# Two-layer backbone with adaptive norms, gated FFNs, convolution and grouped-query attention

A Trainium2 kernel in Tile, and a series of changes to it. Each change is traced through the code, then its result is given.

The kernel keeps activations transposed, 128 channels per partition tile, and runs an FFN, a convolution and an FFN, then an FFN, attention and an FFN. Projection weights stream through `w_prep`, which loads a `raw` tile on the SP queue and splits it into high and low parts, so `mm3` forms a product from three matmuls into PSUM. Activation does copies, bias adds, squares, sigmoids, logarithms and exponentials, while DVE does most of the remaining elementwise arithmetic and the residual updates. Modulation vectors, but for the first two, are computed by small `ada_tasks` steps that `bg` mixes into the projections, and the second group's normalisation is deferred through `pending` and `settle`. PE and SP run in program order, as DVE and Activation do during the boot; elsewhere, a few pinned instructions apart, data dependencies and tile slots order the work.

## The inputs

The reference program's inputs, by name, type and shape:

~~~text
x: float32 [1, 512, 1024]
c: float32 [1, 1024]
ctx: float32 [1, 256, 1024]
c_ctx: float32 [1024]
ada_w: float32 [2, 1024, 9216]
ada_b: float32 [2, 9216]
norm_g: float32 [2, 3, 1024]
final_g: float32 [1024]
ffn_w_in: float32 [2, 2, 1024, 5632]
ffn_w_out: float32 [2, 2, 2816, 1024]
conv_w_in: float32 [1, 1024, 3072]
conv_w: float32 [1, 3, 1024]
conv_w_out: float32 [1, 1024, 1024]
attn_w_qkv: float32 [1, 1024, 1536]
attn_q_g: float32 [1, 128]
attn_k_g: float32 [1, 128]
attn_w_o: float32 [1, 1024, 1024]
~~~

## The kernel

This version passes the check below.

~~~python
import numpy as np
from contextlib import ExitStack, contextmanager
import concourse.bass as bass
import concourse.tile as tile
from concourse import mybir
from concourse._compat import with_exitstack
from concourse.masks import make_identity
F32 = mybir.dt.float32
F32R = mybir.dt.float32r
BF16 = mybir.dt.bfloat16
AF = mybir.ActivationFunctionType
ALU = mybir.AluOpType
AX = mybir.AxisListType
PSUM = bass.MemoryType.PSUM
P = 128
D = 1024
KC = D // P
F = 2816
FC = F // P
NL = 512
NX = 256
NT = NL + NX
HEADS = 8
KVH = 2
HD = 128
EPS = 1e-6
GRID_W = 64
ROPE_THETA = 10000.0
NF = HD // 4
FFN_PARTS = (5, 5, 4, 4, 4)
CONV_PARTS = (4, 4)
ATTN_PARTS = (4, 4)
LAT, CTX = 0, 1
BOTH = ((LAT, 0, NL), (CTX, NL, NX))
HALVES = ((LAT, 0, NL // 2), (LAT, NL // 2, NL // 2))
ORDERED = {mybir.EngineType.PE, mybir.EngineType.SP}
BOOT_ORDERED = {mybir.EngineType.DVE, mybir.EngineType.Activation}
EARLY = ((0, 4), (0, 5))
VECTORS = (("cvec", 2 * KC), ("ada_b", 18 * KC), ("norm_g", 6 * KC), ("final_g", KC), ("conv_w", 3 * KC), ("attn_q_g", 2), ("attn_k_g", 2))
LN_EXP = "natural_log_exp_and_others"
@with_exitstack
def backbone(ctx: ExitStack, tc: tile.TileContext, a: dict, out: bass.AP):
    nc = tc.nc
    act, dve, pe = nc.scalar, nc.vector, nc.tensor
    const = ctx.enter_context(tc.tile_pool(name="const", bufs=1))
    xp = ctx.enter_context(tc.tile_pool(name="xp", bufs=1))
    tmp = ctx.enter_context(tc.tile_pool(name="tmp", bufs=4))
    wp = ctx.enter_context(tc.tile_pool(name="wp", bufs=3))
    def ctile(name, shape, dt=F32):
        return const.tile(shape, dt, name=name, tag=name)
    bank = {}
    @contextmanager
    def psum(**tags):
        with ExitStack() as st:
            for tag, n in tags.items():
                pool = st.enter_context(tc.tile_pool(name=f"ps{tag}", bufs=n, space=PSUM))
                for t in tag:
                    bank[t] = pool, tag
            yield
    def ptile(name, shape=(P, 512)):
        pool, tag = bank[name]
        return pool.tile(list(shape), F32, name=f"ps_{name}", tag=tag)
    packed = ctile("packed", [P, sum(n for _, n in VECTORS)])
    nc.sync.dma_start(packed, a["vectors"])
    vec, at = {}, 0
    for name, n in VECTORS:
        vec[name] = packed[:, at : at + n]
        at += n
    cvec = vec["cvec"].rearrange("p (k v) -> p k v", v=2)
    ada_b = vec["ada_b"].rearrange("p (i m k) -> p i m k", i=2, k=KC)
    norm_g = vec["norm_g"].rearrange("p (i s k) -> p i s k", i=2, k=KC)
    fin_g = vec["final_g"]
    conv_k = vec["conv_w"].rearrange("p (w k) -> p w k", k=KC)
    q_g, k_g = vec["attn_q_g"], vec["attn_k_g"]
    ones_r = ctile("ones_r", [P, P], F32R)
    dve.memset(ones_r.bitcast(F32), 1.0)
    pick = ctile("pick", [P, 2 * HEADS], F32R)
    dve.memset(pick.bitcast(F32), 0.0)
    dve.memset(pick[:, HEADS : HEADS + 1].bitcast(F32), 1.0)
    ones_f = ctile("ones_f", [P, 1])
    dve.memset(ones_f, 1.0)
    ones_b = ctile("ones_b", [P, 1], BF16)
    dve.memset(ones_b, 1.0)
    eps_t = {}
    for dim in (D, HD):
        eps_t[dim] = ctile(f"eps{dim}", [P, 1])
        dve.memset(eps_t[dim], EPS * dim / P)
    ident = ctile("ident", [P, P])
    make_identity(nc, ident)
    mods = [ctile(f"mods{i}", [P, 9, KC, 2]) for i in range(2)]
    scl = ctile("scl", [P, KC, 2])
    gat = ctile("gat", [P, KC, 2])
    stream = []
    def out_items(w, k0, npart):
        per = 4 if 4 * npart <= 2 * KC else 2
        for m0 in range(0, KC, per):
            stream.append((w[:, m0 : m0 + per, k0 : k0 + npart, :], per, npart))
    def w_list():
        for i in range(2):
            for s in range(3):
                if s == 1 and i == 0:
                    j0 = 0
                    for npart in CONV_PARTS:
                        for j in range(j0, j0 + npart):
                            stream.append((a["conv_w_in"][j][:, 0:2], 2, KC))
                            stream.append((a["conv_w_in"][j][:, 2:3], 1, KC))
                        out_items(a["conv_w_out"], j0, npart)
                        j0 += npart
                elif s == 1:
                    for t in range(6):
                        stream.append((a["attn_w_qkv"][t], 2, KC))
                    for h0 in (0, 4):
                        out_items(a["attn_w_o"], h0, 4)
                else:
                    b = 2 * i + (s // 2)
                    f0 = 0
                    for npart in FFN_PARTS:
                        for f in range(f0, f0 + npart):
                            stream.append((a["ffn_w_in"][b, f], 2, KC))
                        out_items(a["ffn_w_out"][b], f0, npart)
                        f0 += npart
    w_list()
    prepped = []
    def w_prep(n):
        src, nu, kc = stream[n]
        raw = wp.tile([P, 2 * D], F32, name=f"raw{n}", tag="raw", bufs=2)
        raw = raw[:, : nu * kc * P].rearrange("p (u k c) -> p u k c", u=nu, c=P)
        nc.sync.dma_start(raw, src)
        units, todo = [], []
        cuts = [slice(0, 4), slice(4, 8)] if n == 0 else [slice(0, kc)]
        per = KC // kc
        for u0 in range(0, nu, per):
            w = min(per, nu - u0)
            th, tl = (wp.tile([P, D], F32R, name=f"w{z}{n}_{u0}", tag="w" + z, bufs=6) for z in "hl")
            th, tl = (t[:, : w * kc * P].rearrange("p (u k c) -> p u k c", u=w, c=P) for t in (th, tl))
            units += [(th[:, u], tl[:, u]) for u in range(w)]
            todo += [(th[:, :, ks], tl[:, :, ks], raw[:, u0 : u0 + w, ks]) for ks in cuts]
        prepped.append(units)
        for t in todo[:: len(cuts)]:
            split(*t)
        return [t for n, t in enumerate(todo) if n % len(cuts)]
    nused = [0]
    def w_ahead(k):
        while len(prepped) < min(nused[0] + k, len(stream)):
            w_prep(len(prepped))
    def w_get(ahead=2):
        w_ahead(ahead)
        units = prepped[nused[0]]
        prepped[nused[0]] = None
        nused[0] += 1
        return units
    def split(dsth, dstl, src):
        act.activation(dsth, src, AF.Copy)
        dve.tensor_tensor(out=dstl, in0=src, in1=dsth.bitcast(F32), op=ALU.subtract)
    silu_c = ctile("silu_c", [P, KC, 2])
    ada_tasks = []
    ada_done = set()
    def ada_setup():
        act.activation(silu_c, cvec, AF.Sigmoid)
        dve.tensor_mul(silu_c, silu_c, cvec)
    def ada_put(i, hm, src_ps, vs):
        ks = slice(4 * (hm % 2), 4 * (hm % 2) + 4)
        for v in vs:
            dve.tensor_tensor(out=mods[i][:, hm // 2, ks, v], in0=src_ps[:, :, v], in1=ada_b[:, i, hm // 2, ks], op=ALU.add)
        ada_done.add((i, hm))
    boot_slots = [0]
    def ada_load(gp, i, hm):
        loaded = []
        for k in range(KC):
            n = boot_slots[0] % 10
            boot_slots[0] += 1
            w = gp.tile([P, 512], F32, name=f"adw{hm}_{k}", tag=f"g{'hl'[n % 2]}{n // 2}")
            nc.sync.dma_start(w, a["ada_w"][i, hm, :, k, :])
            loaded.append(w)
        return loaded
    def ada_direct(i, hm, loaded):
        ps = ptile("B")
        for k, w in enumerate(loaded):
            pe.matmul(ps[:2, :], silu_c[:, k, :], w, start=(k == 0), stop=(k == KC - 1))
            yield
        row = tmp.tile([P, NL], F32, name=f"adr{hm}", tag="t")
        act.activation(row[:2, :512], ps[:2, :], AF.Copy)
        pt = ptile("S", (P, 4, 2))
        for j in range(4):
            pe.transpose(pt[:, j, :], row[:2, j * P : (j + 1) * P], ident[:2, :2])
        ada_put(i, hm, pt, range(2))
    def ada_add(acc, w, k, v, first):
        if first:
            dve.tensor_scalar_mul(acc, w, silu_c[:, k, v : v + 1])
        else:
            dve.scalar_tensor_tensor(out=acc, in0=w, scalar=silu_c[:, k, v : v + 1], in1=acc, op0=ALU.mult, op1=ALU.add)
    def ada_split(i, hm, loaded):
        acc = apool.tile([P, 2, 512], F32, name=f"acc{i}_{hm}", tag="acc")
        for v in range(2):
            for k, w in enumerate(loaded):
                ada_add(acc[:, v, :], w, k, v, k == 0)
                yield
            pt = ptile("S", (P, 4, 2))
            for j in range(4):
                pe.matmul(pt[:, j, v : v + 1], acc[:, v, j * P : (j + 1) * P], ones_f, start=True, stop=True)
            ada_put(i, hm, pt, [v])
            yield
    def ada_task(i, hm, nv):
        st = {}
        def step(q):
            def run():
                if q == 0:
                    st["acc"] = apool.tile([P, 2, 512], F32, name=f"acc{i}_{hm}", tag="acc")
                acc = st["acc"]
                w = apool.tile([P, 2, 512], F32, name=f"aw{i}_{hm}_{q}", tag="aw", bufs=2)
                (nc.sync if (i, hm) in EARLY else nc.scalar).dma_start(w, a["ada_w"][i, hm, :, 2 * q : 2 * q + 2, :])
                for k in range(2):
                    for v in range(nv):
                        ada_add(acc[:, v, :], w[:, k, :], 2 * q + k, v, q == 0 and k == 0)
            return run
        def cut(v):
            acc = st["acc"][:, v, :]
            st["pieces"] = []
            for n in range(3):
                pc = apool.tile([P, 512], BF16, name=f"pc{i}_{hm}_{v}_{n}", tag=f"pc{n}")
                st["pieces"].append(pc)
                act.activation(pc, acc, AF.Copy)
                if n < 2:
                    dve.tensor_tensor(out=acc, in0=acc, in1=pc, op=ALU.subtract)
        def fin(v):
            if v == 0:
                st["pt"] = ptile("S", (P, 4, 2))
            for j in range(4):
                for n, pc in enumerate(st["pieces"]):
                    pe.matmul(st["pt"][:, j, v : v + 1], pc[:, j * P : (j + 1) * P], ones_b, start=(n == 0), stop=(n == 2))
        steps = [(False, step(q)) for q in range(3)]
        steps.append((False, lambda: (step(3)(), cut(0))))
        if nv == 1:
            steps.append((True, lambda: (fin(0), ada_put(i, hm, st["pt"], range(1)))))
        else:
            steps.append((True, lambda: (fin(0), cut(1))))
            steps.append((True, lambda: (fin(1), ada_put(i, hm, st["pt"], range(2)))))
        return steps
    def bg(n=1):
        for q in range(n):
            if ada_tasks and not (q and ada_tasks[0][0]):
                ada_tasks.pop(0)[1]()
    def mod_groups(i, m):
        return 1 if (i == 1 and m >= 5) else 2
    def ada_need(i, m):
        while not {(i, 2 * m), (i, 2 * m + 1)} <= ada_done:
            ada_tasks.pop(0)[1]()
    x_lat = xp.tile([P, KC, NL], F32, name="xl", tag="xl")
    xl = [x_lat[:, m, :] for m in range(KC)]
    ssq = xp.tile([P, NT], F32, name="ssq", tag="ssq")
    xc = [xp.tile([P, NX], F32, name=f"xc{m}", tag=f"xc{m}") for m in range(KC)]
    hh, hl = [None] * KC, [None] * KC
    def xs(m, off, n):
        return xl[m][:, off : off + n] if off < NL else xc[m]
    def sq_add(m, off, n):
        sl = ssq[:, off : off + n]
        if m == 0:
            act.activation(sl, xs(m, off, n), AF.Square)
        else:
            t = tmp.tile([P, NL], F32, name="sq", tag="t")
            act.activation(t[:, :n], xs(m, off, n), AF.Square)
            dve.tensor_add(sl, sl, t[:, :n])
    def preload_ln_exp():
        tc.keep_in_program_order(act.preload_act_table_set(LN_EXP))
    def rsqrt(r, ps, rows, n, dim):
        y = tmp.tile([P, NL], F32, name="y", tag="t")[:rows, :n]
        act.activation(y, ps, AF.Ln, scale=1.0 / dim)
        act.activation(y, y, AF.Exp, scale=-0.5)
        dve.tensor_mul(r, y, y)
        dve.scalar_tensor_tensor(out=r, in0=ps, scalar=-0.5 / dim, in1=r, op0=ALU.mult, op1=ALU.mult)
        dve.scalar_tensor_tensor(out=r, in0=r, scalar=1.5, in1=y, op0=ALU.add, op1=ALU.mult)
    def parts_of(src, n, dim):
        th = tmp.tile([P, NL], F32R, name="th", tag="th", bufs=1)[:, :n]
        tl = tmp.tile([P, NL], F32R, name="tl", tag="tl", bufs=1)[:, :n]
        act.activation(th, src, AF.Identity, bias=eps_t[dim])
        dve.scalar_tensor_tensor(out=tl, in0=src, scalar=eps_t[dim], in1=th.bitcast(F32), op0=ALU.add, op1=ALU.subtract)
        return th, tl
    def rstd_of(th, tl, n, dim, r):
        ps = ptile("S")[:, :n]
        pe.matmul(ps, ones_r, th, start=True, stop=False)
        pe.matmul(ps, ones_r, tl, start=False, stop=True)
        rsqrt(r, ps, P, n, dim)
    def scale_vec(i, s, ks=slice(0, KC)):
        for v in range(mod_groups(i, 3 * s + 1)):
            dve.scalar_tensor_tensor(out=scl[:, ks, v], in0=mods[i][:, 3 * s + 1, ks, v], scalar=1.0, in1=norm_g[:, i, s, ks], op0=ALU.add, op1=ALU.mult)
    def gate_vec(i, s, half):
        ada_need(i, 3 * s + 2)
        nv = mod_groups(i, 3 * s + 2)
        dve.tensor_scalar_mul(gat[:, :, :nv], mods[i][:, 3 * s + 2, :, :nv], 0.5 if half else 1.0)
    def norm_parts(grp):
        v, off, n = grp
        return parts_of(ssq[:, off : off + n], n, D)
    def norm_rstd(grp, th, tl):
        v, off, n = grp
        r = tmp.tile([P, NL], F32, name="r", tag="r", bufs=2)[:, :n]
        rstd_of(th, tl, n, D, r)
        return r
    def scaled(grp, r, m):
        v, off, n = grp
        t = tmp.tile([P, NL], F32, name="t", tag="t")[:, :n]
        dve.scalar_tensor_tensor(out=t, in0=xs(m, off, n), scalar=scl[:, m, v : v + 1], in1=r, op0=ALU.mult, op1=ALU.mult)
        return t
    def norm_mod(i, s, grp, r, ks=range(KC), ts={}):
        v, off, n = grp
        def low(m, t, hs):
            dve.scalar_tensor_tensor(out=hl[m][:, off : off + n], in0=t, scalar=mods[i][:, 3 * s, m, v : v + 1], in1=hs.bitcast(F32), op0=ALU.add, op1=ALU.subtract)
        late = None
        for m in ks:
            if off == 0:
                if m % 2 == 0:
                    pair = xp.tile([P, 2, NT], F32R, name=f"h{m // 2}", tag=f"h{m // 2}")
                    hh[m], hh[m + 1] = pair[:, 0, :], pair[:, 1, :]
                hl[m] = xp.tile([P, NT], F32R, name=f"hl{m}", tag=f"hl{m}")
            t = ts.get(m)
            if t is None:
                t = scaled(grp, r, m)
            hs = hh[m][:, off : off + n]
            act.activation(hs, t, AF.Identity, bias=mods[i][:, 3 * s, m, v : v + 1])
            if late:
                low(*late)
            late = m, t, hs
        low(*late)
    def mm3(ps, wh, wl, xh, xl, first, last):
        pe.matmul(ps, wh, xh, start=first, stop=False)
        pe.matmul(ps, wh, xl, start=False, stop=False)
        pe.matmul(ps, wl, xh, start=False, stop=last)
    def banks(grp, count, own=False):
        v, off, n = grp
        got = []
        tag = "A" if off == 0 else "B"
        if n == 512 or own:
            return [ptile(tag) for _ in range(count)]
        for c in range(0, count, 2):
            t = ptile(tag, (P, 2, 256))
            got += [t[:, 0, :], t[:, 1, :]][: count - c]
        return got
    def project(grp, units, ps, interleave=False, mid=None, hooks={}):
        v, off, n = grp
        up = list(zip(units, ps))
        order = interleave(up) if callable(interleave) else [(k, q) for k in range(KC) for q in up] if interleave else [(k, q) for q in up for k in range(KC)]
        for q, (k, ((wh, wl), p)) in enumerate(order):
            hook = hooks.get(q, mid if 2 * q == len(order) else None)
            if hook:
                hook()
            mm3(p[:, :n], wh[:, k, :], wl[:, k, :], hh[k][:, off : off + n], hl[k][:, off : off + n], k == 0, k == KC - 1)
    pending = []
    results = []
    gates = []
    def settle():
        if pending:
            pending.pop(0)()
    def out_steps(groups, gh, gl, npart, after):
        def run(grp, m0, units):
            v, off, n = grp
            ps = banks(grp, 2)
            for (wh, wl), p in zip(units, ps):
                for f in range(npart):
                    mm3(p[:, :n], wh[:, f, :], wl[:, f, :], gh[f][:, off : off + n], gl[f][:, off : off + n], f == 0, f == npart - 1)
            if gates:
                gates.pop()()
            for u, p in enumerate(ps):
                x = xs(m0 + u, off, n)
                dve.scalar_tensor_tensor(out=x, in0=p[:, :n], scalar=gat[:, m0 + u, v : v + 1], in1=x, op0=ALU.mult, op1=ALU.add)
        held = []
        m0 = 0
        while m0 < KC:
            units = w_get()
            for u0 in range(0, len(units), 2):
                run(groups[0], m0 + u0, units[u0 : u0 + 2])
                if after:
                    held.append((m0 + u0, units[u0 : u0 + 2]))
                    sq_add(m0 + u0, *groups[0][1:])
                    sq_add(m0 + u0 + 1, *groups[0][1:])
                yield
            if not after:
                for u0 in range(0, len(units), 2):
                    run(groups[1], m0 + u0, units[u0 : u0 + 2])
                    yield
            m0 += len(units)
            if after and m0 * 2 == KC:
                preload_ln_exp()
        if after:
            parts = norm_parts(groups[0])
            for m0, units in held[:2]:
                run(groups[1], m0, units)
            after(groups[0], parts)
            for m0, units in held[2:]:
                run(groups[1], m0, units)
                if after is final:
                    for m in range(m0 - 4 if m0 == 4 else m0, m0 + 2):
                        sq_add(m, *groups[1][1:])
            def squares():
                if after is not final:
                    for m in range(KC):
                        sq_add(m, *groups[1][1:])
                pending.append(lambda parts=norm_parts(groups[1]): after(groups[1], parts))
            pending.append(squares)
    def out_phase(*args):
        for _ in out_steps(*args):
            pass
    def gated(gp, count, name):
        return ([gp.tile([P, NT], F32R, name=f"{name}{z}{f}", tag=f"g{z}{f}") for f in range(count)] for z in "hl")
    def ffn(gp, i, s, groups, after, boot=None):
        gh, gl = gated(gp, max(FFN_PARTS), "g")
        def tail(grp, f, ps, pinned=False):
            v, off, n = grp
            t = tmp.tile([P, NL], F32, name="sg", tag="t")[:, :n]
            sig = act.activation(t, ps[0][:, :n], AF.Sigmoid)
            if pinned:
                tc.keep_in_program_order(sig)
            dve.tensor_mul(t, t, ps[0][:, :n])
            dve.tensor_mul(t, t, ps[1][:, :n])
            split(gh[f][:, off : off + n], gl[f][:, off : off + n], t)
        def first(lat, cxt):
            units = [w_get(1), w_get(1)]
            ps = [banks(lat, 2), banks(lat, 2)]
            halves = lambda up: [(k, q) for ks, us in ((0, (0, 2)), (0, (2, 4)), (4, (0, 4))) for k in range(ks, ks + 4) for q in up[slice(*us)]]
            project(lat, units[0] + units[1], ps[0] + ps[1], interleave=halves, hooks={q: boot for q in range(11)})
            units.append(w_get(1))
            boot()
            ps.append([ptile("B"), ptile("B")])
            project(lat, units[2], ps[2], hooks={4: boot, 10: boot})
            for c in (2, 0, 1):
                tail(lat, c, ps[c])
            boot()
            for c in range(3):
                ps = banks(cxt, 2)
                project(cxt, units[c], ps)
                bg()
                tail(cxt, c, ps)
        for pi, npart in enumerate(FFN_PARTS):
            f = 0
            if boot and pi == 0:
                first(*groups)
                f = 3
            while f < npart:
                cnt = 2 if (pi == 0 and f == 0) else 1
                units = [w_get() for _ in range(cnt)]
                rate = 2 if (i, s, pi) == (0, 0, 0) else 1
                for grp in groups:
                    if cnt == 2:
                        ps = [banks(grp, 2, own=True) for c in range(cnt)] if grp is groups[0] else []
                        for c in range(cnt):
                            if grp is not groups[0]:
                                ps.append(banks(grp, 2))
                            project(grp, units[c], ps[c], interleave=(c == 0 and grp is groups[0]), mid=settle if c else None)
                            if rate == 2:
                                bg()
                            if grp is groups[0]:
                                settle() if c == 0 else None
                            else:
                                tail(grp, f + c, ps[c])
                    else:
                        ps = [banks(grp, 2)]
                        project(grp, units[0][:1], ps[0][:1])
                        if grp is groups[0]:
                            bg(rate)
                        project(grp, units[0][1:], ps[0][1:])
                        bg(rate)
                        tail(grp, f, ps[0])
                    if cnt == 2 and grp is groups[0]:
                        for c in range(cnt):
                            tail(grp, f + c, ps[c], pinned=True)
                f += cnt
            if pi == 0:
                gates.append(lambda: gate_vec(i, s, True))
            out_phase(groups, gh, gl, npart, after if pi == len(FFN_PARTS) - 1 else None)
    def conv(gp, i, s, groups, after):
        gh, gl = gated(gp, max(CONV_PARTS), "z")
        def head(grp, ps):
            v, off, n = grp
            u = gp.tile([P, NL + 2], F32, name="u", tag="u", bufs=2)
            dve.memset(u[:, 0:1], 0.0)
            dve.memset(u[:, n + 1 : n + 2], 0.0)
            t = tmp.tile([P, NL], F32, name="cv", tag="t")[:, :n]
            act.activation(t, ps[0][:, :n], AF.Copy)
            dve.tensor_mul(u[:, 1 : n + 1], t, ps[1][:, :n])
            return u
        def tail(grp, j, jj, u, p):
            v, off, n = grp
            y = tmp.tile([P, NL], F32, name="cy", tag="t")[:, :n]
            dve.tensor_scalar_mul(y, u[:, 0:n], conv_k[:, 0, j : j + 1])
            dve.scalar_tensor_tensor(out=y, in0=u[:, 1 : n + 1], scalar=conv_k[:, 1, j : j + 1], in1=y, op0=ALU.mult, op1=ALU.add)
            dve.scalar_tensor_tensor(out=y, in0=u[:, 2 : n + 2], scalar=conv_k[:, 2, j : j + 1], in1=y, op0=ALU.mult, op1=ALU.add)
            dve.tensor_mul(y, y, p[:, :n])
            split(gh[jj][:, off : off + n], gl[jj][:, off : off + n], y)
        j = 0
        for pi, npart in enumerate(CONV_PARTS):
            for jj in range(npart):
                first = pi == 0 and jj == 0
                cv = w_get()
                bb = w_get()
                us = {}
                for grp in groups:
                    ps = banks(grp, 2, own=first)
                    project(grp, cv, ps, interleave=first)
                    settle()
                    us[grp] = head(grp, ps)
                    bg(2)
                    ps = banks(grp, 1)
                    project(grp, bb, ps, mid=settle)
                    tail(grp, j, jj, us[grp], ps[0])
                j += 1
            if pi == 0:
                gates.append(lambda: gate_vec(i, s, False))
            out_phase(groups, gh, gl, npart, after if pi == 1 else None)
    def attention(gp, i, s, after):
        isq = HD ** -0.5
        kh, kl = ([gp.tile([P, NT], F32R, name=f"k{z}{g}", tag=f"k{z}{g}") for g in range(KVH)] for z in "hl")
        vh, vl = ([gp.tile([P, 6, HD], F32R, name=f"v{z}{g}", tag=f"v{z}{g}") for g in range(KVH)] for z in "hl")
        qf = [gp.tile([P, NL], F32, name=f"qf{h}", tag=f"qf{h}") for h in range(HEADS)]
        rq = gp.tile([P, 4, HEADS], F32, name="rq", tag="rq")
        nrq = gp.tile([P, 4, HEADS], F32, name="nrq", tag="nrq")
        with tc.tile_pool(name="rope", bufs=1) as rp, psum(A=4, B=2, S=1, Q=1):
            rope_c = rp.tile([P, NL], F32, name="rope_c", tag="rope_c")
            rope_s = rp.tile([P, NL], F32, name="rope_s", tag="rope_s")
            pq = ptile("Q", (HEADS, NL))
            def turned(dst, p, g, n):
                w = tmp.tile([P, NL], F32, name="hw", tag="t")[:, :n]
                for b in range(4):
                    act.activation(w[32 * b : 32 * b + 32], p[32 * (b ^ 1) : 32 * (b ^ 1) + 32], AF.Copy)
                dve.scalar_tensor_tensor(out=dst, in0=p, scalar=g[:, 0:1], in1=rope_c, op0=ALU.mult, op1=ALU.mult)
                dve.scalar_tensor_tensor(out=w, in0=w, scalar=g[:, 1:2], in1=rope_s, op0=ALU.mult, op1=ALU.mult)
                dve.tensor_add(dst, dst, w)
            def k_head(p, u, grp):
                v, off, n = grp
                t = tmp.tile([P, NL], F32, name="hs", tag="t")[:, :n]
                act.activation(t, p, AF.Square)
                parts = parts_of(t, n, HD)
                q = tmp.tile([P, NL], F32, name="hq", tag="r", bufs=2)[:, :n]
                if v == LAT:
                    turned(q, p, k_g, n)
                else:
                    dve.tensor_scalar_mul(q, p, k_g[:, 0:1])
                def post():
                    r = tmp.tile([P, NL], F32, name="hr", tag="t")[:, :n]
                    rstd_of(*parts, n, HD, r)
                    dve.tensor_mul(q, q, r)
                    split(kh[u][:, off : off + n], kl[u][:, off : off + n], q)
                return post
            def q_head(p, h):
                t = tmp.tile([P, NL], F32, name="hs", tag="t")
                act.activation(t, p, AF.Square)
                th, tl = parts_of(t, NL, HD)
                turned(qf[h], p, q_g, NL)
                def post():
                    pe.matmul(pq, pick[:, HEADS - h : 2 * HEADS - h], th, start=(h == 0), stop=False)
                    pe.matmul(pq, pick[:, HEADS - h : 2 * HEADS - h], tl, start=False, stop=(h == HEADS - 1))
                return post
            lat, cxt = BOTH
            heads = []
            def behind(n):
                work = {}
                def step(j):
                    if j:
                        work["post"]()
                    if j < n:
                        work["post"] = heads.pop(0)()
                if n:
                    step(0)
                return {3 * j + 2 * (n == 1): lambda j=j: step(j) for j in range(1, n + 1)}
            def q_project(h, n, tag="A"):
                p = ptile(tag)
                project(lat, wq[h % 2 : h % 2 + 1], [p], hooks=behind(n))
                heads.append(lambda: q_head(p, h))
            def k_project(grp, n):
                ps = banks(grp, 2, own=(grp is lat))
                project(grp, wk, ps, interleave=(grp is lat), hooks=behind(n))
                heads.extend(lambda u=u: k_head(ps[u][:, : grp[2]], u, grp) for u in range(KVH))
            wk, wq = w_get(), w_get()
            nc.sync.dma_start(rope_c, a["rope_c"])
            nc.sync.dma_start(rope_s, a["rope_s"])
            k_project(lat, 0)
            settle()
            q_project(0, 0)
            settle()
            q_project(1, 0)
            wq = w_get(1)
            q_project(2, 0, "B")
            k_project(cxt, 1)
            w_ahead(1)
            for h in range(3, HEADS):
                if h % 2 == 0:
                    wq = w_get()
                q_project(h, 2 if 4 <= h < 7 else 1)
            wv = w_get()
            w_ahead(1)
            for sc in range(6):
                post = heads.pop(0)() if heads else None
                p = ptile("B", (P, 2, 256))[:, 0, :]
                ts = slice(sc * P, (sc + 1) * P)
                for k in range(KC):
                    if post and k == KC // 2:
                        post()
                    wvh, wvl = (t[:, 2 * (k % 4) : 2 * (k % 4) + 2, :] for t in wv[k // 4])
                    pe.matmul(p, hh[k][:, ts], wvh, start=(k == 0), stop=False)
                    pe.matmul(p, hl[k][:, ts], wvh, start=False, stop=False)
                    pe.matmul(p, hh[k][:, ts], wvl, start=False, stop=(k == KC - 1))
                for g in range(KVH):
                    pg = p[:, g * HD : (g + 1) * HD]
                    act.activation(vh[g][:, sc, :], pg, AF.Copy)
                    dve.tensor_tensor(out=vl[g][:, sc, :], in0=pg, in1=vh[g][:, sc, :].bitcast(F32), op=ALU.subtract)
                if sc == 3:
                    r8 = tmp.tile([P, NL], F32, name="r8", tag="r", bufs=2)[:HEADS, :]
                    rsqrt(r8, pq, HEADS, NL, HD)
            pt = ptile("S", (P, 4, HEADS))
            for b in range(4):
                pe.transpose(pt[:, b, :], r8[:, b * P : (b + 1) * P], ident[:HEADS, :HEADS])
            dve.tensor_scalar_mul(rq, pt, isq)
            dve.tensor_scalar_mul(nrq, pt, -isq)
        def o_tiles(g):
            if g == 0:
                ts = [xp.tile([P, NT], F32R, name=f"oa{f}", tag=f"hl{f}") for f in range(8)]
            else:
                ts = [gp.tile([P, NL], F32R, name=f"ob{f}", tag=f"qf{f}") for f in range(4)]
                ts += [gp.tile([P, NT], F32R, name=f"oc{t}", tag=t) for t in ("kh0", "kl0", "vh0", "vl0")]
            return [t[:, :NL] for t in ts[:4]], [t[:, :NL] for t in ts[4:]]
        with tc.tile_pool(name="core", bufs=2) as cp, psum(C=2, O=1), ExitStack() as more:
            more.enter_context(psum(T=3))
            gates.append(lambda: gate_vec(i, s, False))
            st = {}
            def scores(h, blk):
                g = h // 4
                if blk == 0:
                    qh = tmp.tile([P, NL], F32R, name="qh", tag="r", bufs=2)
                    ql = tmp.tile([P, NL], F32R, name="ql", tag=("th", "tl")[h % 2], bufs=1)
                    split(qh, ql, qf[h])
                    st[h] = qh, ql
                qh, ql = st[h]
                qs = slice(blk * P, (blk + 1) * P)
                sc = ptile("C", (P, 1024))[:, :NT]
                for off, n in ((0, NL), (NL, NX)):
                    p = sc[:, off : off + n]
                    pe.matmul(p, qh[:, qs], kh[g][:, off : off + n], start=True, stop=False)
                    pe.matmul(p, qh[:, qs], kl[g][:, off : off + n], start=False, stop=False)
                    pe.matmul(p, ql[:, qs], kh[g][:, off : off + n], start=False, stop=True)
                sm = tmp.tile([P, 4], F32, name="sm", tag="st", bufs=4)
                dve.reduce_max(sm[:, 0:1], sc, axis=AX.X)
                dve.tensor_mul(sm[:, 1:2], sm[:, 0:1], nrq[:, blk, h : h + 1])
                pr = cp.tile([P, NT], F32, name="pr", tag="pr")
                act.activation(pr, sc, AF.Exp, bias=sm[:, 1:2], scale=rq[:, blk, h : h + 1], accum_out=sm[:, 2:3])
                dve.reciprocal(sm[:, 3:4], sm[:, 2:3])
                if blk % 2:
                    act.activation(pr, pr, AF.Copy, scale=sm[:, 3:4])
                else:
                    dve.tensor_scalar_mul(pr, pr, sm[:, 3:4])
                return pr
            def turn(h, blk, pr):
                half, qq = divmod(blk, 2)
                if qq == 0:
                    st["p"] = [xp.tile([P, 6, 2 * P], F32R, name=f"p{z}", tag=f"h{2 * half + z}") for z in range(2)]
                ph, pl = st["p"]
                for c0 in (0, 3):
                    pt = ptile("T", (P, 4, P))[:, :3, :]
                    for c in range(3):
                        pe.transpose(pt[:, c, :], pr[:, (c0 + c) * P : (c0 + c + 1) * P], ident)
                    at = slice(c0, c0 + 3), slice(qq * P, (qq + 1) * P)
                    split(ph[:, *at], pl[:, *at], pt)
                return ph, pl
            def values(h, half, ph, pl):
                g = h // 4
                if half == 0:
                    st["po"] = ptile("O", (P, 2, 2 * P))
                    if h % 4 == 0:
                        st["o"] = o_tiles(g)
                p = st["po"][:, half, :]
                for c in range(6):
                    mm3(p, vh[g][:, c, :], vl[g][:, c, :], ph[:, c, :], pl[:, c, :], c == 0, c == 5)
                hs = slice(half * 2 * P, (half + 1) * 2 * P)
                oh, ol = st["o"]
                split(oh[h % 4][:, hs], ol[h % 4][:, hs], p)
            blocks = [(h, blk) for h in range(HEADS) for blk in range(4)]
            ready = [scores(*blocks[0]), scores(*blocks[1])]
            late = None
            filler = iter(())
            for n, (h, blk) in enumerate(blocks):
                if n + 2 < len(blocks):
                    ready.append(scores(*blocks[n + 2]))
                p = turn(h, blk, ready[n])
                ready[n] = None
                if late:
                    values(*late)
                    if late[:2] == (3, 1):
                        more.close()
                        more.enter_context(psum(T=2, AB=1))
                        filler = out_steps(HALVES, *st["o"], 4, None)
                    late = None
                elif n > 16:
                    next(filler, None)
                if blk % 2:
                    late = (h, blk // 2, *p)
            values(*late)
            for _ in filler:
                pass
            oh, ol = st["o"]
        with psum(A=4, B=3, S=1):
            out_phase(HALVES, oh, ol, 4, after)
    def final(grp, parts):
        v, off, n = grp
        r = norm_rstd(grp, *parts)
        def scaled():
            for m in range(KC):
                x = xs(m, off, n)
                dve.scalar_tensor_tensor(out=x, in0=x, scalar=fin_g[:, m : m + 1], in1=r, op0=ALU.mult, op1=ALU.mult)
                if m % 2:
                    pair = out[m - 1 : m + 1, :, off : off + n].rearrange("m p n -> p m n")
                    nc.sync.dma_start(pair, x_lat[:, m - 1 : m + 1, off : off + n])
        results.append(scaled)
    for i in range(2):
        for hm in range(18):
            if i or hm > 3:
                ada_tasks.extend(ada_task(i, hm, mod_groups(i, hm // 2)))
    def then(i, s):
        def go(grp, parts):
            if grp[1] == 0:
                ada_need(i, 3 * s)
                ada_need(i, 3 * s + 1)
                scale_vec(i, s)
            norm_mod(i, s, grp, norm_rstd(grp, *parts))
        return go
    with tc.tile_pool(name="apool", bufs=1) as apool, tc.tile_pool(name="g0", bufs=1) as gp, psum(A=4, B=3, S=1):
        lat, cxt = BOTH
        boot_order = ctx.enter_context(ExitStack())
        boot_order.enter_context(tc.manual_schedule(engines=BOOT_ORDERED))
        ada_setup()
        scale = ada_direct(0, 2, ada_load(gp, 0, 2))
        for _ in range(KC):
            next(scale)
        for m in range(KC):
            nc.sync.dma_start(xl[m], a["x"][m, :, :NL])
        preload_ln_exp()
        shift = ada_direct(0, 0, ada_load(gp, 0, 0))
        for _ in range(3):
            next(shift)
        for m in range(KC):
            sq_add(m, 0, NL)
        parts = norm_parts(lat)
        r = norm_rstd(lat, *parts)
        for _ in range(3):
            next(shift)
        next(scale, None)
        for _ in range(2):
            next(shift)
        scale_vec(0, 0, slice(0, 4))
        ts = {m: scaled(lat, r, m) for m in range(2)}
        next(shift, None)
        rest = w_prep(0)
        norm_mod(0, 0, lat, r, range(2), ts)
        for t in rest:
            split(*t)
        norm_mod(0, 0, lat, r, range(2, 4))
        def boot_steps():
            scale = ada_direct(0, 3, ada_load(gp, 0, 3))
            shift = ada_load(gp, 0, 1)
            for m in range(KC):
                nc.sync.dma_start(xc[m], a["x"][m, :, NL:])
            for _ in range(KC):
                next(scale)
                yield
            shift = ada_split(0, 1, shift)
            for _ in range(KC):
                next(shift)
            next(scale, None)
            scale_vec(0, 0, slice(4, 8))
            for _ in range(2):
                yield
            next(shift)
            norm_mod(0, 0, lat, r, range(4, 8))
            yield
            for m in range(KC):
                sq_add(m, NL, NX)
                next(shift)
            parts = norm_parts(cxt)
            yield
            rx = norm_rstd(cxt, *parts)
            yield
            next(shift)
            norm_mod(0, 0, cxt, rx)
            yield
            boot_order.close()
        steps = boot_steps()
        boot = lambda: next(steps, None)
        ffn(gp, 0, 0, BOTH, then(0, 1), boot)
        conv(gp, 0, 1, BOTH, then(0, 2))
        ffn(gp, 0, 2, BOTH, then(1, 0))
        ffn(gp, 1, 0, BOTH, then(1, 1))
        bg(len(ada_tasks))
    with tc.tile_pool(name="g1", bufs=1) as gp:
        attention(gp, 1, 1, then(1, 2))
    with tc.tile_pool(name="g2", bufs=1) as gp, psum(A=4, B=3, S=1):
        ffn(gp, 1, 2, HALVES, final)
        settle()
        settle()
        for scaled in results:
            scaled()
def _rope_tables():
    t = np.arange(NL)
    row = (t // GRID_W).astype(np.float32)
    col = (t % GRID_W).astype(np.float32)
    inv = (np.float32(ROPE_THETA) ** (-np.arange(NF, dtype=np.float32) / np.float32(NF))).astype(np.float32)
    c = np.empty((P, NL), np.float32)
    s = np.empty((P, NL), np.float32)
    for ax, pos in enumerate((row, col)):
        ang = inv[:, None] * pos[None, :]
        for half in range(2):
            sl = slice(64 * ax + 32 * half, 64 * ax + 32 * half + 32)
            c[sl] = np.cos(ang)
            s[sl] = np.sin(ang) if half else -np.sin(ang)
    return c, s
def _layout(i):
    def arr(name):
        return np.asarray(i[name])
    def vec(v):
        return v.reshape(*v.shape[:-1], KC, P)
    o = {}
    xt = np.concatenate([arr("x")[0], arr("ctx")[0]], axis=0).T
    o["x"] = xt.reshape(KC, P, NT)
    o["cvec"] = np.stack([vec(arr("c")[0]).T, vec(arr("c_ctx")).T], axis=-1)
    o["ada_w"] = arr("ada_w").reshape(2, KC, P, 18, 512).transpose(0, 3, 2, 1, 4)
    o["ada_b"] = arr("ada_b").reshape(2, 9, KC, P).transpose(3, 0, 1, 2)
    o["norm_g"] = vec(arr("norm_g")).transpose(3, 0, 1, 2)
    o["final_g"] = vec(arr("final_g")).T
    o["ffn_w_in"] = arr("ffn_w_in").reshape(4, KC, P, 2, FC, P).transpose(0, 4, 2, 3, 1, 5)
    o["ffn_w_out"] = arr("ffn_w_out").reshape(4, FC, P, KC, P).transpose(0, 2, 3, 1, 4)
    w = arr("conv_w_in")[0].reshape(KC, P, 3, KC, P).transpose(3, 1, 2, 0, 4)
    o["conv_w_in"] = w[:, :, [1, 2, 0]]
    o["conv_w"] = vec(arr("conv_w")[0]).transpose(2, 0, 1)
    o["conv_w_out"] = arr("conv_w_out")[0].reshape(KC, P, KC, P).transpose(1, 2, 0, 3)
    w = arr("attn_w_qkv")[0].reshape(KC, P, 6, 2, P)
    qk = w.transpose(2, 1, 3, 0, 4)
    v = w[:, :, 5].transpose(1, 0, 2, 3).reshape(1, P, 2, KC, P)
    o["attn_w_qkv"] = np.concatenate([qk[4:5], qk[0:4], v], axis=0)
    for n in ("attn_q_g", "attn_k_g"):
        g = arr(n)[0].reshape(2, 2, NF)
        o[n] = np.stack([g.reshape(P), g[:, ::-1].reshape(P)], axis=1)
    o["attn_w_o"] = arr("attn_w_o")[0].reshape(KC, P, KC, P).transpose(1, 2, 0, 3)
    o["rope_c"], o["rope_s"] = _rope_tables()
    o["vectors"] = np.concatenate([o.pop(n).reshape(P, -1) for n, _ in VECTORS], axis=1)
    return {k: np.ascontiguousarray(v, dtype=np.float32) for k, v in o.items()}
def kernel(**inputs):
    import concourse.bacc as _bacc
    import concourse.tile as _tile
    from concourse.bass_utils import run_bass_kernel_spmd as _run
    nc = _bacc.Bacc("TRN2", target_bir_lowering=False, num_devices=1)
    arrays, args = {}, {}
    for name, v in _layout(inputs).items():
        arrays[f"in_{name}"] = v
        args[name] = nc.dram_tensor(f"in_{name}", v.shape, F32, kind="ExternalInput").ap()
    out = nc.dram_tensor("out_0", (KC, P, NL), F32, kind="ExternalOutput").ap()
    with _tile.TileContext(nc) as tc, tc.manual_schedule(engines=ORDERED):
        backbone(tc, args, out)
    r = _run(nc, [arrays], core_ids=[0])
    got = r.results[0]["out_0"]
    return np.ascontiguousarray(got.reshape(D, NL).T)[None]
~~~

## The check

Each version is built for the chip and then run in the instruction-level simulator with its race detector on. The run must end, and the outputs must be finite and agree with the reference within bounds. A version can fail by a data race (a PSUM bank conflict among them), a semaphore race, a deadlock, NaN or inf, wrong values, a read of memory that it has not written, or a refusal by the build. The simulator fills memory that was never written with NaN and refuses most reads of bytes that still belong to an earlier tile. Tile gives a tile its slot at its first write; tiles of one tag take their slots in the order in which the code first writes them, while other ready work may be reordered; a deadlock over slots is found when the kernel is built.

## Change 1, to the kernel above

This one passes the check and is taken as given; some later changes start from it.

~~~diff
--- before.py
+++ after.py
@@ -33,7 +33,7 @@
 LAT, CTX = 0, 1
 BOTH = ((LAT, 0, NL), (CTX, NL, NX))
 HALVES = ((LAT, 0, NL // 2), (LAT, NL // 2, NL // 2))
-ORDERED = {mybir.EngineType.PE, mybir.EngineType.SP}
+ORDERED = {mybir.EngineType.PE, mybir.EngineType.SP, mybir.EngineType.Activation}
 BOOT_ORDERED = {mybir.EngineType.DVE, mybir.EngineType.Activation}
 EARLY = ((0, 4), (0, 5))
 VECTORS = (("cvec", 2 * KC), ("ada_b", 18 * KC), ("norm_g", 6 * KC), ("final_g", KC), ("conv_w", 3 * KC), ("attn_q_g", 2), ("attn_k_g", 2))
@@ -513,7 +513,9 @@
         nrq = gp.tile([P, 4, HEADS], F32, name="nrq", tag="nrq")
         with tc.tile_pool(name="rope", bufs=1) as rp, psum(A=4, B=2, S=1, Q=1):
             rope_c = rp.tile([P, NL], F32, name="rope_c", tag="rope_c")
+            nc.sync.dma_start(rope_c, a["rope_c"])
             rope_s = rp.tile([P, NL], F32, name="rope_s", tag="rope_s")
+            nc.sync.dma_start(rope_s, a["rope_s"])
             pq = ptile("Q", (HEADS, NL))
             def turned(dst, p, g, n):
                 w = tmp.tile([P, NL], F32, name="hw", tag="t")[:, :n]
@@ -549,44 +551,30 @@
                 return post
             lat, cxt = BOTH
             heads = []
-            def behind(n):
-                work = {}
-                def step(j):
-                    if j:
-                        work["post"]()
-                    if j < n:
-                        work["post"] = heads.pop(0)()
-                if n:
-                    step(0)
-                return {3 * j + 2 * (n == 1): lambda j=j: step(j) for j in range(1, n + 1)}
-            def q_project(h, n, tag="A"):
-                p = ptile(tag)
-                project(lat, wq[h % 2 : h % 2 + 1], [p], hooks=behind(n))
-                heads.append(lambda: q_head(p, h))
-            def k_project(grp, n):
+            def next_head():
+                return heads.pop(0)() if heads else None
+            def q_project(h, mid):
+                ps = banks(lat, 1)
+                project(lat, wq[h % 2 : h % 2 + 1], ps, mid=mid)
+                heads.append(lambda: q_head(ps[0], h))
+            def k_project(grp, mid):
                 ps = banks(grp, 2, own=(grp is lat))
-                project(grp, wk, ps, interleave=(grp is lat), hooks=behind(n))
+                project(grp, wk, ps, interleave=(grp is lat), mid=mid)
                 heads.extend(lambda u=u: k_head(ps[u][:, : grp[2]], u, grp) for u in range(KVH))
             wk, wq = w_get(), w_get()
-            nc.sync.dma_start(rope_c, a["rope_c"])
-            nc.sync.dma_start(rope_s, a["rope_s"])
-            k_project(lat, 0)
+            k_project(lat, None)
             settle()
-            q_project(0, 0)
-            settle()
-            q_project(1, 0)
-            wq = w_get(1)
-            q_project(2, 0, "B")
-            k_project(cxt, 1)
-            w_ahead(1)
-            for h in range(3, HEADS):
+            q_project(0, settle)
+            q_project(1, next_head())
+            k_project(cxt, next_head())
+            for h in range(2, HEADS):
                 if h % 2 == 0:
                     wq = w_get()
-                q_project(h, 2 if 4 <= h < 7 else 1)
+                q_project(h, next_head())
             wv = w_get()
             w_ahead(1)
             for sc in range(6):
-                post = heads.pop(0)() if heads else None
+                post = next_head()
                 p = ptile("B", (P, 2, 256))[:, 0, :]
                 ts = slice(sc * P, (sc + 1) * P)
                 for k in range(KC):
~~~

## Change 2, to the kernel above

This one passes the check and is taken as given; a later change starts from it.

~~~diff
--- before.py
+++ after.py
@@ -438,12 +438,12 @@
                 units = [w_get() for _ in range(cnt)]
                 rate = 2 if (i, s, pi) == (0, 0, 0) else 1
                 for grp in groups:
-                    if cnt == 2:
-                        ps = [banks(grp, 2, own=True) for c in range(cnt)] if grp is groups[0] else []
+                    if cnt > 1:
+                        ps = [banks(grp, 2, own=(c < 4 - cnt)) for c in range(cnt)] if grp is groups[0] else []
                         for c in range(cnt):
                             if grp is not groups[0]:
                                 ps.append(banks(grp, 2))
-                            project(grp, units[c], ps[c], interleave=(c == 0 and grp is groups[0]), mid=settle if c else None)
+                            project(grp, units[c], ps[c], interleave=(c == 0 and grp is groups[0]), mid=settle if cnt == 2 and c else None)
                             if rate == 2:
                                 bg()
                             if grp is groups[0]:
@@ -513,7 +513,9 @@
         nrq = gp.tile([P, 4, HEADS], F32, name="nrq", tag="nrq")
         with tc.tile_pool(name="rope", bufs=1) as rp, psum(A=4, B=2, S=1, Q=1):
             rope_c = rp.tile([P, NL], F32, name="rope_c", tag="rope_c")
+            nc.sync.dma_start(rope_c, a["rope_c"])
             rope_s = rp.tile([P, NL], F32, name="rope_s", tag="rope_s")
+            nc.sync.dma_start(rope_s, a["rope_s"])
             pq = ptile("Q", (HEADS, NL))
             def turned(dst, p, g, n):
                 w = tmp.tile([P, NL], F32, name="hw", tag="t")[:, :n]
~~~

## Change 3, on top of change 2

~~~diff
--- before.py
+++ after.py
@@ -33,7 +33,7 @@
 LAT, CTX = 0, 1
 BOTH = ((LAT, 0, NL), (CTX, NL, NX))
 HALVES = ((LAT, 0, NL // 2), (LAT, NL // 2, NL // 2))
-ORDERED = {mybir.EngineType.PE, mybir.EngineType.SP}
+ORDERED = {mybir.EngineType.PE, mybir.EngineType.SP, mybir.EngineType.DVE, mybir.EngineType.Activation}
 BOOT_ORDERED = {mybir.EngineType.DVE, mybir.EngineType.Activation}
 EARLY = ((0, 4), (0, 5))
 VECTORS = (("cvec", 2 * KC), ("ada_b", 18 * KC), ("norm_g", 6 * KC), ("final_g", KC), ("conv_w", 3 * KC), ("attn_q_g", 2), ("attn_k_g", 2))
@@ -350,10 +350,12 @@
         if pending:
             pending.pop(0)()
     def out_steps(groups, gh, gl, npart, after):
-        def run(grp, m0, units):
+        def run(grp, m0, units, between=None):
             v, off, n = grp
             ps = banks(grp, 2)
-            for (wh, wl), p in zip(units, ps):
+            for u, ((wh, wl), p) in enumerate(zip(units, ps)):
+                if between and u:
+                    between()
                 for f in range(npart):
                     mm3(p[:, :n], wh[:, f, :], wl[:, f, :], gh[f][:, off : off + n], gl[f][:, off : off + n], f == 0, f == npart - 1)
             if gates:
@@ -381,9 +383,8 @@
                 preload_ln_exp()
         if after:
             parts = norm_parts(groups[0])
-            for m0, units in held[:2]:
-                run(groups[1], m0, units)
-            after(groups[0], parts)
+            run(groups[1], *held[0])
+            run(groups[1], *held[1], lambda: after(groups[0], parts))
             for m0, units in held[2:]:
                 run(groups[1], m0, units)
                 if after is final:
@@ -434,7 +435,7 @@
                 first(*groups)
                 f = 3
             while f < npart:
-                cnt = 2 if (pi == 0 and f == 0) else 1
+                cnt = (3 if groups is HALVES else 2) if (pi == 0 and f == 0) else 1
                 units = [w_get() for _ in range(cnt)]
                 rate = 2 if (i, s, pi) == (0, 0, 0) else 1
                 for grp in groups:
@@ -447,7 +448,7 @@
                             if rate == 2:
                                 bg()
                             if grp is groups[0]:
-                                settle() if c == 0 else None
+                                settle() if c < cnt - 1 else None
                             else:
                                 tail(grp, f + c, ps[c])
                     else:
@@ -458,7 +459,7 @@
                         project(grp, units[0][1:], ps[0][1:])
                         bg(rate)
                         tail(grp, f, ps[0])
-                    if cnt == 2 and grp is groups[0]:
+                    if cnt > 1 and grp is groups[0]:
                         for c in range(cnt):
                             tail(grp, f + c, ps[c], pinned=True)
                 f += cnt
@@ -513,9 +514,7 @@
         nrq = gp.tile([P, 4, HEADS], F32, name="nrq", tag="nrq")
         with tc.tile_pool(name="rope", bufs=1) as rp, psum(A=4, B=2, S=1, Q=1):
             rope_c = rp.tile([P, NL], F32, name="rope_c", tag="rope_c")
-            nc.sync.dma_start(rope_c, a["rope_c"])
             rope_s = rp.tile([P, NL], F32, name="rope_s", tag="rope_s")
-            nc.sync.dma_start(rope_s, a["rope_s"])
             pq = ptile("Q", (HEADS, NL))
             def turned(dst, p, g, n):
                 w = tmp.tile([P, NL], F32, name="hw", tag="t")[:, :n]
~~~

The change orders DVE and Activation, projects three items together for `HALVES`, calls `after` inside a `run`, and drops the earlier rope loads. Two things are to be checked: whether the `split` that the third `w_get()` emits can get `wh` and `wl` slots without waiting on work ordered behind it, and whether the first half's three `banks` calls fit the four `A` banks.

Each `ffn_w_in` item has two units of eight chunks, so `w_prep` gives it two `wh` tiles out of six. For `HALVES`, `units` now calls `w_get()` three times before any `project`. Each call prepares one item ahead, so the third emits the `split` of a fourth item while three items hold all six slots.

That `split` begins with `act.activation(dsth, src, AF.Copy)`, which needs a seventh slot. The first item's slots are freed only after `project` has read them for `groups[1]`. Those matmuls read second-half `hh` and `hl`, still to be written by the queued `squares` and `after`. `settle()` emits them after the first two projections: `AF.Square` in `sq_add`, then `AF.Identity` in `norm_mod`. Activation is in program order, so both stand behind the waiting copy. The copy waits for PE, PE for the norm, and the norm for the copy.

The banks fit: `c < 4 - cnt` gives the first call two `A` banks, and the other two calls pack 256-column pairs into one each, four in all. The slot circle deadlocks the build.

Verdict: it deadlocks.

Result: the version deadlocked.

~~~text
DeadlockException: Deadlock detected!
Tile wh141_0_19747 (needed by I-19751, InstActivation from kernel.py::153) is waiting for a slot of tag 'wh' of pool 'wp' (bufs=6); all of that tag's slots are held by wh138_0_19458, wh138_1_19460, wh139_0_19727, wh139_1_19729, wh140_0_19737, wh140_1_19739.
Tile raw143_20274 (needed by I-20275, InstDMACopy from kernel.py::128) is waiting for a slot of tag 'raw' of pool 'wp' (bufs=2); all of that tag's slots are held by raw141_19745, raw142_20154.
If the tiles on a line above must be live at the same time, raise bufs= for their tag or give some of them another tag.
  line 851, in kernel: with _tile.TileContext(nc) as tc, tc.manual_schedule(engines=ORDERED):
~~~

## Change 4, on top of change 1

~~~diff
--- before.py
+++ after.py
@@ -33,7 +33,7 @@
 LAT, CTX = 0, 1
 BOTH = ((LAT, 0, NL), (CTX, NL, NX))
 HALVES = ((LAT, 0, NL // 2), (LAT, NL // 2, NL // 2))
-ORDERED = {mybir.EngineType.PE, mybir.EngineType.SP, mybir.EngineType.Activation}
+ORDERED = {mybir.EngineType.PE, mybir.EngineType.SP}
 BOOT_ORDERED = {mybir.EngineType.DVE, mybir.EngineType.Activation}
 EARLY = ((0, 4), (0, 5))
 VECTORS = (("cvec", 2 * KC), ("ada_b", 18 * KC), ("norm_g", 6 * KC), ("final_g", KC), ("conv_w", 3 * KC), ("attn_q_g", 2), ("attn_k_g", 2))
@@ -463,7 +463,7 @@
                             tail(grp, f + c, ps[c], pinned=True)
                 f += cnt
             if pi == 0:
-                gates.append(lambda: gate_vec(i, s, True))
+                gate_vec(i, s, True)
             out_phase(groups, gh, gl, npart, after if pi == len(FFN_PARTS) - 1 else None)
     def conv(gp, i, s, groups, after):
         gh, gl = gated(gp, max(CONV_PARTS), "z")
@@ -502,7 +502,7 @@
                     tail(grp, j, jj, us[grp], ps[0])
                 j += 1
             if pi == 0:
-                gates.append(lambda: gate_vec(i, s, False))
+                gate_vec(i, s, False)
             out_phase(groups, gh, gl, npart, after if pi == 1 else None)
     def attention(gp, i, s, after):
         isq = HD ** -0.5
@@ -605,7 +605,7 @@
             return [t[:, :NL] for t in ts[:4]], [t[:, :NL] for t in ts[4:]]
         with tc.tile_pool(name="core", bufs=2) as cp, psum(C=2, O=1), ExitStack() as more:
             more.enter_context(psum(T=3))
-            gates.append(lambda: gate_vec(i, s, False))
+            gate_vec(i, s, False)
             st = {}
             def scores(h, blk):
                 g = h // 4
~~~

The change takes Activation out of `ORDERED` and calls `gate_vec` at once in `ffn`, `conv` and `attention` instead of queueing it in `gates`. Two things are to be checked: whether every read of the previous `gat` values precedes the earlier overwrite, and whether `ada_need` in `attention` finds its entries already in `ada_done`, with no task left that needs `apool` or an `S` bank.

`gat` is read only in `run`, as `scalar=gat[:, m0 + u, v : v + 1]`. `out_phase` exhausts `out_steps`, including the `held` runs of `groups[1]`, before a sublayer returns; what stays in `pending` is squares and norms, which do not read `gat`. The call at `pi == 0`, or at the opening of the `core` pool, is thus emitted after every read of the old values and before the first new `run`. DVE may be reordered, but the overwrite depends on those reads. Between the new and the old calling points in `ffn` and `conv` there is no `bg`, so `ada_need` pops the same steps.

`ada_tasks` receives 24 tasks of six steps and 8 of five, 184 steps. Every `bg` call pops at least one while any remain. There are 60 calls in each of the first three `ffn` runs and 16 in `conv`, 196 in all. The list is empty before `attention`, so `(1, 10)` and `(1, 11)` are in `ada_done` and `ada_need` emits nothing there. No closed `apool` or absent `S` bank is asked for.

Verdict: it passes the check.

Result: the version passed the check.

## Change 5, on top of change 1

~~~diff
--- before.py
+++ after.py
@@ -33,7 +33,7 @@
 LAT, CTX = 0, 1
 BOTH = ((LAT, 0, NL), (CTX, NL, NX))
 HALVES = ((LAT, 0, NL // 2), (LAT, NL // 2, NL // 2))
-ORDERED = {mybir.EngineType.PE, mybir.EngineType.SP, mybir.EngineType.Activation}
+ORDERED = {mybir.EngineType.PE, mybir.EngineType.SP}
 BOOT_ORDERED = {mybir.EngineType.DVE, mybir.EngineType.Activation}
 EARLY = ((0, 4), (0, 5))
 VECTORS = (("cvec", 2 * KC), ("ada_b", 18 * KC), ("norm_g", 6 * KC), ("final_g", KC), ("conv_w", 3 * KC), ("attn_q_g", 2), ("attn_k_g", 2))
@@ -350,10 +350,12 @@
         if pending:
             pending.pop(0)()
     def out_steps(groups, gh, gl, npart, after):
-        def run(grp, m0, units):
+        def run(grp, m0, units, between=None):
             v, off, n = grp
             ps = banks(grp, 2)
-            for (wh, wl), p in zip(units, ps):
+            for u, ((wh, wl), p) in enumerate(zip(units, ps)):
+                if between and u:
+                    between()
                 for f in range(npart):
                     mm3(p[:, :n], wh[:, f, :], wl[:, f, :], gh[f][:, off : off + n], gl[f][:, off : off + n], f == 0, f == npart - 1)
             if gates:
~~~

The change takes Activation out of `ORDERED` and gives `run` in `out_steps` an optional `between` callback, called before its second unit's matmuls. Two things are to be checked: whether the head steps in `attention` get their `t`, `th` and `tl` slots without a deadlock when Activation may be reordered, and whether every call of `run` still emits the same matmuls and updates in the same order.

A head writes `hs` in tag `t`, then one `th` and one `tl` in `parts_of`; `turned` adds `hw`, and a key's post step adds `hr` and `y`. `hs` is dead after `parts_of` and `hw` after `turned`, so two of the four `t` slots are enough. `th` and `tl` have one slot each. `project` calls `mid` halfway, and that post step emits the PE matmuls that read them; the next `next_head()` is evaluated only after that projection. For the last four queries the `sc` loop calls `post()` halfway in the same way. The context norm's pair is likewise read inside `q_project(0, settle)`. Tiles of one tag are first written in code order, so a reordered Activation cannot give a later head the slot first. Each wait is on work emitted earlier, and no circle forms.

`run` is called with three arguments at all four sites, for `groups[0]`, for `groups[1]` without `after`, and for `held[:2]` and `held[2:]`. `between` is therefore `None` and `if between and u:` is false. `enumerate(zip(units, ps))` yields the same pairs in the same order, so the `mm3` calls, the `gates` check and the updates of `x` are unchanged.

Verdict: it passes the check.

Result: the version passed the check.

## Change 6, on top of change 1

~~~diff
--- before.py
+++ after.py
@@ -33,7 +33,7 @@
 LAT, CTX = 0, 1
 BOTH = ((LAT, 0, NL), (CTX, NL, NX))
 HALVES = ((LAT, 0, NL // 2), (LAT, NL // 2, NL // 2))
-ORDERED = {mybir.EngineType.PE, mybir.EngineType.SP, mybir.EngineType.Activation}
+ORDERED = {mybir.EngineType.PE, mybir.EngineType.SP, mybir.EngineType.DVE, mybir.EngineType.Activation}
 BOOT_ORDERED = {mybir.EngineType.DVE, mybir.EngineType.Activation}
 EARLY = ((0, 4), (0, 5))
 VECTORS = (("cvec", 2 * KC), ("ada_b", 18 * KC), ("norm_g", 6 * KC), ("final_g", KC), ("conv_w", 3 * KC), ("attn_q_g", 2), ("attn_k_g", 2))
@@ -438,12 +438,12 @@
                 units = [w_get() for _ in range(cnt)]
                 rate = 2 if (i, s, pi) == (0, 0, 0) else 1
                 for grp in groups:
-                    if cnt == 2:
-                        ps = [banks(grp, 2, own=True) for c in range(cnt)] if grp is groups[0] else []
+                    if cnt > 1:
+                        ps = [banks(grp, 2, own=(c < 4 - cnt)) for c in range(cnt)] if grp is groups[0] else []
                         for c in range(cnt):
                             if grp is not groups[0]:
                                 ps.append(banks(grp, 2))
-                            project(grp, units[c], ps[c], interleave=(c == 0 and grp is groups[0]), mid=settle if c else None)
+                            project(grp, units[c], ps[c], interleave=(c == 0 and grp is groups[0]), mid=settle if cnt == 2 and c else None)
                             if rate == 2:
                                 bg()
                             if grp is groups[0]:
~~~

The change adds DVE to `ORDERED` and rewrites the `cnt == 2` branch of `ffn` with conditions on `cnt`. Two things are to be checked: whether `scores`, issued two blocks ahead of `turn`, gets its `pr` slot of two without a cycle among PE, DVE and Activation in program order, and whether `own` and `mid` keep the bank and `settle` pattern for each `cnt` that occurs.

`pr` has two slots, and iteration n emits `scores` for block n + 2 before `turn` for block n. The `AF.Exp` of n + 2 thus waits for block n's transposes, emitted after it but running on PE. On PE they follow the score matmuls of n + 2, whose `C` tile is freed by block n's `reduce_max` and `AF.Exp`. They read block n's scaled `pr`, finished on DVE or Activation two iterations earlier. Their two `T` banks come from block n - 1 or n - 2, whose copies and subtracts stand ahead of the waiting `AF.Exp` and of `dve.reciprocal`. On DVE, `dve.reciprocal` holds back its own block's scaling, block n's subtracts and what follows them, none of which block n's transposes need. No circle closes among the three engines.

`cnt` is 2 for `pi == 0 and f == 0`, else 1. For 2, `c < 4 - cnt` holds for `c` 0 and 1, so four `A` banks are taken. `settle()` still runs after `c` 0 and as `mid` of `c` 1, before `groups[1]` is projected. For 1, `cnt > 1` sends control to `else`, which the diff leaves alone.

Verdict: it passes the check.

Result: the version passed the check.
